# A change to a kernel

A Trainium2 kernel in raw Bass for eight cores. Each change is traced through the code before it is run; then its result is given, and at the end why.

## The inputs

From the reference program:

~~~python
D_MODEL = 4096
BATCH = 4
SEQ = 2048
DEPTH = 1
SGU_WIDTH = D_MODEL
SGU_GROUPS = 16
SGU_GROUP_DIM = SGU_WIDTH // SGU_GROUPS
CHUNK = 128
DIFF_HEADS = 16
DIFF_HEAD_DIM = D_MODEL // (2 * DIFF_HEADS)
DIFF_V_DIM = 2 * DIFF_HEAD_DIM
DIFF_QK_WIDTH = DIFF_HEADS * 2 * DIFF_HEAD_DIM
DIFF_WIDTH = DIFF_HEADS * DIFF_V_DIM
Q_BLOCK = 128
D_FF = 11008
CONV_WIDTH = 3
EPS = 1e-6
NEG_INF = -1e30
IN_SPLITS = (SGU_WIDTH, SGU_WIDTH, DIFF_QK_WIDTH, DIFF_QK_WIDTH, DIFF_WIDTH, SGU_WIDTH, DIFF_WIDTH)
IN_WIDTH = sum(IN_SPLITS)
kernel_name = "hybrid_sgu_diffattn_convffn_adaln"
def setup_inputs(seed: int = 0) -> dict:
    key = jax.random.key(seed)
    ks = jax.random.split(key, 24)
    L, D, F = DEPTH, D_MODEL, D_FF
    nrm = lambda k, shape, s: jax.random.normal(k, shape, jnp.float32) * s
    return {
        "x": nrm(ks[0], (BATCH, SEQ, D), 1.0),
        "c": nrm(ks[1], (BATCH, D), 1.0),
        "w_ada": nrm(ks[2], (L, D, 6 * D), 0.5 * D ** -0.5),
        "b_ada": nrm(ks[3], (L, 6 * D), 0.02),
        "norm1_g": 1.0 + nrm(ks[4], (L, D), 0.02),
        "norm2_g": 1.0 + nrm(ks[5], (L, D), 0.02),
        "w_in": nrm(ks[6], (L, D, IN_WIDTH), D ** -0.5),
        "sgu_norm_g": 1.0 + nrm(ks[7], (L, SGU_WIDTH), 0.02),
        "w_spatial": nrm(ks[8], (L, SGU_GROUPS, CHUNK, CHUNK), CHUNK ** -0.5),
        "b_spatial": 1.0 + nrm(ks[9], (L, SGU_GROUPS, CHUNK), 0.02),
        "q_norm_g": 1.0 + nrm(ks[10], (L, DIFF_HEAD_DIM), 0.02),
        "k_norm_g": 1.0 + nrm(ks[11], (L, DIFF_HEAD_DIM), 0.02),
        "lambda_q1": nrm(ks[12], (L, DIFF_HEAD_DIM), 0.1),
        "lambda_k1": nrm(ks[13], (L, DIFF_HEAD_DIM), 0.1),
        "lambda_q2": nrm(ks[14], (L, DIFF_HEAD_DIM), 0.1),
        "lambda_k2": nrm(ks[15], (L, DIFF_HEAD_DIM), 0.1),
        "subln_g": 1.0 + nrm(ks[16], (L, DIFF_V_DIM), 0.02),
        "w_out": nrm(ks[17], (L, D, D), D ** -0.5),
        "w_ff_up": nrm(ks[18], (L, D, 2 * F), D ** -0.5),
        "conv_w": nrm(ks[19], (L, CONV_WIDTH, 2 * F), CONV_WIDTH ** -0.5),
        "conv_b": nrm(ks[20], (L, 2 * F), 0.02),
        "w_ff_down": nrm(ks[21], (L, F, D), F ** -0.5),
    }
~~~

## The kernel

This version passes the check below. Parts that the changes do not touch are left out, as marked.

~~~python
import math
from contextlib import ExitStack
import numpy as np
import concourse.bass as bass
import concourse.mybir as mybir
from concourse.bass_utils import run_bass_kernel_spmd
F32 = mybir.dt.float32
BF16 = mybir.dt.bfloat16
I32 = mybir.dt.int32
AF = mybir.ActivationFunctionType
ALU = mybir.AluOpType
AX = mybir.AxisListType
# ... lines 13 to 16 left out
def tiles_of(n, tw):
    return [(t0, min(tw, n - t0)) for t0 in range(0, n, tw)]
def even_tiles(n, mx):
    k = -(-n // mx)
    out, t = [], 0
    for i in range(k):
        w = n // k + (1 if i < n % k else 0)
        out.append((t, w))
# ... lines 25 to 35 stand in the diff
        self.NALI = max([256] + [r.nali for r in self.roles])
        o, n = {}, 0
        for name, w in [("ali", self.NALI), ("subg", 256), ("cT", self.FC), ("bada", 6 * self.FC), ("n1g", self.FC), ("n2g", self.FC),
                        ("sgug", self.FC), ("qg", 1), ("kg", 1), ("lam", 4), ("eps", 1),
                        ("convw", 3 * 2 * self.FFC), ("convb", 2 * self.FFC)]:
            o[name] = (n, w)
            n += w
        self.coff, self.NCST = o, n
class Role:
    def __init__(self, c, half):
        self.half = half
        if half == 0:
            self.ctx, self.base, self.lt, self.qo, self.nq, self.no, self.halo = 0, 0, c.CUT, 0, c.CUT, c.CUT, 0
        else:
            self.ctx, self.base, self.lt = c.BASE, c.BASE, c.S - c.BASE
            self.halo = 2
            self.qo = c.CUT - 2 - c.BASE
            self.nq, self.no = c.S - c.CUT + 2, c.S - c.CUT
        self.lk = self.base + self.lt
        self.nkb = -(-self.lk // 128)
        self.lb0 = self.base // 128
        self.nlb = self.nkb - self.lb0
        self.qblocks = []
        for b in range(self.nlb):
            s, e = max(b * 128, self.qo), min(b * 128 + 128, self.lt)
            self.qblocks.append((self.lb0 + b, s - b * 128, e - s, s - self.qo))
        self.nali = c.H * self.nkb
        self.ltiles = even_tiles(self.lt, 512)
        self.qtiles = even_tiles(self.nq, 512)
        self.otiles = even_tiles(self.no, 512)
    def rows(self, kb):
        return min(128, self.lk - kb * 128)
class Sem:
    def __init__(self, h, name):
        self.h, self.name, self.count = h, name, 0
class SemPool:
    def __init__(self, nc, stack):
        self.nc, self.stack, self.h = nc, stack, []
# ... lines 74 to 77 left out
class Buf:
    __slots__ = ("name", "last_w", "readers", "over")
    def __init__(self, name, over=()):
        self.name, self.last_w, self.readers, self.over = name, None, {}, list(over)
class Op:
    __slots__ = ("eng", "fns", "deps", "sem", "val", "needs_sig", "is_dma", "idx")
class Prog:
    ENG = ("pe", "act", "dve", "pool", "sp")
    def __init__(self, pool):
        self.pool, self.nsem = pool, 0
        self.q = {e: [] for e in self.ENG}
        self.nops = 0
# ... lines 90 to 93 left out
    dsem = sem
    def op(self, eng, fns, reads=(), writes=(), dsem=None, deps=(), acc=False):
        if callable(fns):
            fns = [fns]
        o = Op()
        o.eng, o.fns, o.is_dma = eng, fns, dsem is not None
        o.sem = o.val = None
        o.needs_sig = False
        o.idx = self.nops
        self.nops += 1
        dd = {id(d): d for d in deps if d is not None}
        for b in reads:
            if b.last_w is not None:
                dd[id(b.last_w)] = b.last_w
        for b in writes:
            for ob in b.over:
                if ob.last_w is not None:
                    dd[id(ob.last_w)] = ob.last_w
                for r in ob.readers.values():
                    dd[id(r)] = r
            b.over = []
            if b.last_w is not None and not (acc and b.last_w.eng == eng and not b.last_w.is_dma):
                dd[id(b.last_w)] = b.last_w
            for r in b.readers.values():
                dd[id(r)] = r
        o.deps = list(dd.values())
        for d in o.deps:
            d.needs_sig = True
        key = ("dma", o.idx) if o.is_dma else eng
        for b in reads:
            b.readers[key] = o
        for b in writes:
            b.last_w = o
            b.readers = {}
        if o.is_dma:
            o.sem = dsem
            dsem.count += 16 * len(fns)
            o.val = dsem.count
            o.needs_sig = True
        self.q[eng].append(o)
        return o
# ... lines 135 to 169 left out
class Arena:
    def __init__(self, ap, lo, hi):
        self.ap, self.top, self.hi = ap, lo, hi
    def alloc(self, shape, dt):
        n = 1
        for s in shape[1:]:
            n *= s
        words = n if dt != BF16 else (n + 1) // 2
        off = self.top
        self.top += words
        assert self.top <= self.hi, f"arena overflow {self.top} > {self.hi}"
        v = self.ap[:, off:off + words]
        if dt != F32:
            v = v.bitcast(dt)[:, 0:n]
        if len(shape) == 3:
            v = v.rearrange("p (a b) -> p a b", a=shape[1])
        elif len(shape) == 4:
            v = v.rearrange("p (a b c) -> p a b c", a=shape[1], b=shape[2])
        return v
class Ring:
    def __init__(self, P, A, name, n, shape, dt, dma=False, over=(), views=None):
        self.v = views or [A.alloc(shape, dt) for _ in range(n)]
        self.b = [Buf(f"{name}{i}", over) for i in range(n)]
        self.s = [P.dsem(f"{name}{i}") for i in range(n)] if dma else None
        self.n, self.i = n, 0
    def next(self):
        k = self.i % self.n
        self.i += 1
        return k
class Front:
    def __init__(self, X, dst, Bd, src, tiles, A, nx):
        c, P = X.c, X.P
        self.X, self.dst, self.Bd, self.src, self.tiles, self.FC = X, dst, Bd, src, tiles, c.FC
        tw = max(w for _, w in tiles)
        n = sum(w for _, w in tiles)
        self.xin = Ring(P, A, "fx", nx, [128, tw], F32, dma=True)
        self.sq = Ring(P, A, "fsq", 2, [128, tw], F32)
        self.acc = A.alloc([128, n], F32)
        self.rsb = A.alloc([128, n], F32)
        self.rsT = A.alloc([128, -(-n // 128)], F32)
        nt = len(tiles)
        self.Bacc, self.Brsb, self.BrsT = ([Buf(f"f{k}{i}") for i in range(nt)] for k in "abt")
        self.bufs = self.xin.b + self.sq.b + self.Bacc + self.Brsb + self.BrsT
        self.todo = [(ti, fc) for ti in range(nt) for fc in range(c.FC)]
        self.got = []
# ... lines 215 to 218 left out
    def load(self, fc, a, w):
        k = self.xin.next()
        xv = self.xin.v[k][:, 0:w]
        self.X.P.op("sp", lambda e: e.dma_start(out=xv, in_=self.src[fc * 128:(fc + 1) * 128, a:a + w]), writes=[self.xin.b[k]], dsem=self.xin.s[k])
        return xv, self.xin.b[k]
    def raw(self, ti, fc):
        X, P = self.X, self.X.P
# ... lines 226 to 240 left out
    def roots(self, ti):
        X, P = self.X, self.X.P
        assert X.cur == LNEXP
        a, w = self.tiles[ti]
        D = X.c.D
# ... lines 246 to 258 left out
    def token_sum(self, ti, b, m, o, bk):
        X = self.X
        X.P.op("pe", lambda e: e.matmul(o, lhsT=self.acc[:, b:b + m], rhs=X.ones_f[:, 0:2], start=True, stop=True), reads=[self.Bacc[ti], X.Bones], writes=[X.Bps[bk]], acc=True)
    def invert(self, src, dst, m, bk, B):
        X, P = self.X, self.X.P
# ... lines 264 to 269 left out
    def final(self, ti, fc):
        X, P = self.X, self.X.P
# ... lines 272 to 279 left out
    def gen(self, fn, ti):
        for fc in range(self.FC):
            fn(ti, fc)
            yield
class Ctx:
    def __init__(self, c, r, P, T, arena, AW, ps):
        self.c, self.r, self.P, self.T, self.arena, self.AW, self.ps = c, r, P, T, arena, AW, ps
        self.Bps = [Buf(f"ps{i}") for i in range(8)]
        self.clk = 0.0
        self.delayed = []
        self.pend = set()
        self.bg = None
        self.bg_every = 1e9
        self.bg_last = 0.0
# ... lines 294 to 300 stand in the diff
            due = [d for d in self.delayed if d[0] <= self.clk]
            if not due:
                break
            d = min(due, key=lambda x: (x[0], x[1]))
# ... lines 305 to 309 left out
    def bg_step(self):
        try:
            next(self.bg)
# ... lines 313 to 339 left out
    def force(self, key):
        while key in self.pend:
            d = min(self.delayed, key=lambda x: (x[0], x[1]))
            self.delayed.remove(d)
            self.done(d)
# ... lines 345 to 363 left out
    def mm(self, bk, out, pairs, reads, ncols, sub=4):
        n = len(pairs)
        self.busy.add(bk)
        for s in range(0, n, sub):
            fns = [(lambda e, l=l, rr=rr, i=i: e.matmul(out, lhsT=l, rhs=rr, start=(i == 0), stop=(i == n - 1)))
# ... lines 369 to 373 left out
    def cc(self, name, i=0, w=1):
        o, _ = self.c.coff[name]
        return self.cst[:, o + i:o + i + w]
    def setup(self):
        c, r, P, T = self.c, self.r, self.P, self.T
        FC = c.FC
        AW = self.AW
# ... lines 381 to 402 left out
        P.op("sp", lambda e: e.dma_start(out=self.cst, in_=T["cst"]), writes=[self.Bcst], dsem=P.dsem("cst"))
        idt = P.dsem("id")
        P.op("sp", [lambda e: e.dma_start(out=self.ident, in_=T["msk"][:, 0, :]),
                    lambda e: e.dma_start(out=self.tri, in_=T["msk"][:, 1, :])], writes=[self.Bid], dsem=idt)
# ... lines 407 to 434 left out
    def w_issue(self, now):
        P = self.P
        while self.issued < len(self.stream):
# ... lines 438 to 442 left out
            P.op("pool", lambda e, dst=dst, src=src: e.dma_start(out=dst.rearrange("p a b -> p (a b)"), in_=src),
                 writes=[self.wr.b[k]], dsem=self.wr.s[k])
# ... lines 445 to 447 left out
        self.slot_of, self.before = [], []
# ... lines 449 to 469 left out
        c, P = self.c, self.P
# ... lines 471 to 487 left out
    def fill(self, dst, Bd, src, t0, tiles, A, over, AX1, over1, AX2, over2):
        c, P = self.c, self.P
        FC, D = c.FC, c.D
# ... lines 491 to 494 left out
        acc = A.alloc([128, tw_max], F32); Bacc = Buf("acc", over)
        rs = [A.alloc([128, w], F32) for _, w in tiles]
        Brs = [Buf(f"rs{i}", over) for i in range(len(tiles))]
        def load(xin, ti, fc):
# ... lines 499 to 501 left out
            P.op("sp", lambda e: e.dma_start(out=xv, in_=src[fc * 128:(fc + 1) * 128, t0 + a:t0 + a + w]), writes=[xin.b[k]], dsem=xin.s[k])
# ... lines 503 to 524 left out
        def steps(fn, xin):
# ... lines 526 to 538 left out
    def norm_epi(self, bk, o, w, gname, dst, Bdst, after=None, key=None):
        P = self.P
        sqb = self.sqb
# ... lines 542 to 566 left out
    def gemm_t(self, wv, wb, hb, Bh, htiles, lt, epi, span=None):
        lo, hi = span or (0, lt)
# ... lines 569 to 575 left out
    def mixer(self):
        c, r, P, T = self.c, self.r, self.P, self.T
        D, H, FC = c.D, c.H, c.FC
        W = lambda kind, h: T["w_in"][kind * (D // 256) + h]
        OU, OVA, OQ, OK, OVB, OGA, OGB = range(7)
        LT, NQ = r.lt, r.nq
        hloc = Arena(self.arena, self.R2, self.R1).alloc([128, FC, LT], BF16)
        A1 = Arena(self.arena, self.R1, self.WR0)
        ada_late = [self.ada_unit(part, p) for part in (2, 3, 4, 5) for p in range(D // 256)]
        hold = min(6, len(ada_late))
        ada_hold = ada_late[len(ada_late) - hold:]
        ada_late = ada_late[:len(ada_late) - hold]
# ... lines 588 to 594 stand in the diff
        else:
            n0, src = r.ctx, T["x_ctx"]
            hx = A1.alloc([128, FC, n0], BF16)
            AF1 = Arena(self.arena, self.R2, self.R1)
        tiles0 = tiles_of(n0, 384)
        NT = len(tiles0)
        B0 = [Buf(f"h{i}") for i in range(NT)]
        fr = Front(self, hx, B0, src, tiles0, AF1, 12)
        st = Ring(P, A1, "st", 4 if r.half else 12, [128, 512 if r.half else 256], BF16, dma=True)
        for k in range(3, 5):
            self.wr.v.append(AF1.alloc([128, FC, 256], BF16))
            self.wr.b.append(Buf(f"w{k}"))
            self.wr.s.append(P.dsem(f"w{k}"))
        over1 = fr.bufs + st.b + self.wr.b[3:]
# ... lines 609 to 615 left out
        units = [scale_unit(p, u) for p, u in enumerate(scale)]
        def v_raw(h, wv, wb, span):
            def epi(b, m, bk, o):
                ti = b * 128 // 384
                self.force(("rs", ti))
# ... lines 621 to 627 stand in the diff
                self.bg_drain()
                if ti + 1 < NT:
                    self.bg_set(fr.gen(fr.raw, ti + 1), 0.85 * ng * -(-w // 128) * blk)
                for h, (wv, wb) in enumerate(held):
                    v_raw(h, wv, wb, (a, a + w))
        def v_last(held):
            P.op("dve", lambda e: e.tensor_copy(out=self.shb, in_=self.modT[:, 0:FC]), reads=[self.Bmod[0]], writes=[self.Bshb])
            fr.again()
            for ti, (a, w) in enumerate(tiles0):
                for i, (wv, wb) in enumerate(held):
                    v_raw(H - ng + i, wv, wb, (a, a + w))
# ... lines 639 to 653 left out
        else:
# ... lines 655 to 657 left out
            Bh = [Buf(f"h{i}", gone) for i in range(len(ftiles))]
            self.sqb = Ring(P, A1, "sqb", 2, [128, 512], BF16)
            self.rq = Ring(P, A1, "rq", 1, [128, 512], F32)
            q1, q2 = self.fill(hloc, Bh, T["x_loc"], 0, ftiles, A1, [], Arena(self.arena, self.R2, self.R1), gone,
                               Arena(self.arena, self.WR0 + 2 * self.SW, self.MID), [self.wr.b[2]])
            for b in Bh:
# ... lines 664 to 670 stand in the diff
                    x()
                    yield
            def k_ctx(h, wv, wb, tiles):
                def epi(l, t0, w, bk, o):
# ... lines 675 to 681 stand in the diff
                for ti, t in enumerate(tiles0):
                    if ti == NT - 1:
                        self.bg_drain()
                    for h, (wv, wb) in enumerate(held):
                        k_ctx(h, wv, wb, [t])
                if H > nk:
                    span = (H - nk) * 2 * FC * sum(w / 2.4 + 2.5 for _, w in ctt)
                    self.bg_set(fill_gen(), span * 0.9 / len(fills))
            nk = min(2, ng)
            units += self.together([(W(OK, h), None, 2, None, 2) for h in range(nk)], k_first)
            for h in range(nk, H):
                units.append((W(OK, h), lambda wv, wb, h=h: k_ctx(h, wv, wb, ctt), 2, None, 2))
# ... lines 694 to 707 stand in the diff
                dv = self.vst.v[k][0:m, :]
# ... lines 709 to 715 stand in the diff
                if ti == len(ftiles) - 1:
                    self.bg_drain()
                if ti == 0:
                    va_bufs()
                for h, (wv, wb) in enumerate(held):
                    va(h, wv, wb, (a, a + w))
# ... lines 722 to 725 left out
        for h in range(h0, H):
            def cva(wv, wb, h=h):
# ... lines 728 to 732 left out
                if h == H - 1:
                    self.tab(LNEXP)
                    P.op("dve", lambda e: e.tensor_reduce(out=self.sst, in_=self.ssq, axis=AX.X, op=ALU.add), reads=[self.Bssq], writes=[self.Brv])
                    P.op("act", lambda e: e.activation(out=self.sst, in_=self.sst, func=AF.Ln, bias=self.cc("eps"), scale=1.0 / D),
                         reads=[self.Bcst], writes=[self.Brv])
                    P.op("act", lambda e: e.activation(out=self.rvA, in_=self.sst, func=AF.Exp, scale=-0.5), writes=[self.Brv])
            if r.half == 1 and h < 2:
                units.append((W(OVA, h), cva, 2 if h == 0 else (2,), None, 0 if h else 2))
            else:
                seq.append((W(OVA, h), cva, True))
        hd = {}
# ... lines 744 to 776 stand in the diff
            for k in range(2):
                P.op("dve", lambda e, k=k: e.memset(hd["V"].v[k][:, :, 256:257], 1.0), writes=[hd["V"].b[k]])
        def load_head(h):
            k = h % 2
            KT, V = hd["KT"], hd["V"]
# ... lines 782 to 795 stand in the diff
            for l in range(2):
                self.mm(bk, o[:, l:l + 1], [(wv[:, kc, l * 128:(l + 1) * 128], self.shb[:, kc:kc + 1]) for kc in range(FC)], [wb, self.Bshb], 1, sub=FC)
            bv, dg = self.bv.v[0], self.dg.v[0]
            P.op("dve", lambda e: e.tensor_copy(out=bv, in_=o), reads=[self.Bps[bk]], writes=[self.bv.b[0]])
            for l in range(2):
                P.op("dve", lambda e, l=l: e.tensor_scalar_mul(out=dg[:, l, :], in0=self.ident, scalar1=bv[:, l:l + 1]), reads=[self.bv.b[0], self.Bid], writes=[self.dg.b[0]], acc=True)
            def spread():
                b2 = self.bank()
                o2 = self.ps[:, b2 * 512:b2 * 512 + 256]
                P.op("pe", lambda e: e.matmul(o2, lhsT=self.ones_f, rhs=dg.rearrange("p a b -> p (a b)"), start=True, stop=True), reads=[self.dg.b[0], self.Bones], writes=[self.Bps[b2]])
                P.op("dve", lambda e: e.tensor_scalar_mul(out=self.bl.v[h % 2], in0=o2, scalar1=self.omlam), reads=[self.Bps[b2], self.Blam], writes=[self.bl.b[h % 2]])
                if r.half == 1:
                    P.op("dve", lambda e: e.tensor_copy(out=self.vb.v[0], in_=o2), reads=[self.Bps[b2]], writes=[self.vb.b[0]])
            self.later(2000, spread, ["bias"])
        def load_sgu(h):
            m = r.rows(r.nkb - 1)
            full = r.nlb if m == 128 else r.nlb - 1
# ... lines 813 to 819 stand in the diff
        for j, (g, o, w, q0) in enumerate(r.qblocks):
            if w == 128 and groups and len(groups[-1]) < 4 and r.qblocks[groups[-1][0]][2] == 128:
                groups[-1].append(j)
            else:
                groups.append([j])
        def sgu_items(h):
            wsT = self.wsT
            P.op("dve", lambda e: e.tensor_tensor(out=wsT.v[0], in0=wsT.v[0], in1=self.tri, op=ALU.mult), reads=[self.Bid], writes=[wsT.b[0]])
            for j in range(r.nlb):
                m = r.rows(r.lb0 + j)
                P.op("dve", lambda e, j=j, m=m: e.tensor_scalar_mul(out=self.wsj.v[j][0:m, :], in0=wsT.v[0][0:m, :], scalar1=self.rvA[0:m, j:j + 1]),
# ... lines 831 to 836 left out
        def sgu_group(h, js, e2):
            nb = len(js)
            g, o, w, q0 = r.qblocks[js[0]]
            bk = self.bank()
            pv = self.ps[:, bk * 512:bk * 512 + nb * w]
            fns = []
            for i, j in enumerate(js):
                m = r.rows(r.lb0 + j)
                fns.append(lambda e, i=i, j=j, m=m: e.matmul(pv[:, i * w:(i + 1) * w], lhsT=hd["vA"].v[0][0:m, j, e2 * 128:(e2 + 1) * 128],
                                                             rhs=self.wsj.v[j][0:m, o:o + w], start=True, stop=True))
            P.op("pe", fns, reads=[hd["vA"].b[0]] + [self.wsj.b[j] for j in js], writes=[self.Bps[bk]])
            mx = self.mix.next()
            mv = self.mix.v[mx][:, 0:nb * w]
            P.op("dve", lambda e: e.scalar_tensor_tensor(out=mv.rearrange("p (a b) -> p a b", a=nb), in0=pv.rearrange("p (a b) -> p a b", a=nb),
                                                         scalar=self.cc("sgug", 2 * h + e2), in1=self.bsp.v[0][:, None, o:o + w].to_broadcast([128, nb, w]),
                                                         op0=ALU.mult, op1=ALU.add), reads=[self.Bps[bk], self.bsp.b[0], self.Bcst], writes=[self.mix.b[mx]])
            sl = slice(q0, q0 + nb * w)
# ... lines 854 to 860 stand in the diff
            BK, BV, BQ = hd["KT"].b[k], hd["V"].b[k], hd["QT"].b[k]
            pts = {}
# ... lines 863 to 895 stand in the diff
                O = self.ps[0:w, 6 * 512:8 * 512].rearrange("p (a b) -> p a b", a=2)
                ri = self.rl.next()
                rl, Brl = self.rl.v[ri][0:w, :], self.rl.b[ri]
                P.op("dve", lambda e: e.reciprocal(out=rl[:, 0:2].rearrange("p (a b) -> p a b", a=2), in_=O[:, :, 256:257]), reads=[self.Bps[6], self.Bps[7]], writes=[Brl])
                oi = self.oo.next()
                ov, Bo = self.oo.v[oi][0:w, :], self.oo.b[oi]
                P.op("dve", lambda e: e.scalar_tensor_tensor(out=ov, in0=O[:, 0, 0:256], scalar=rl[:, 0:1], in1=self.bl.v[h % 2][0:w, :], op0=ALU.mult, op1=ALU.add),
                     reads=[self.Bps[6], Brl, self.bl.b[h % 2]], writes=[Bo])
                P.op("dve", lambda e: e.tensor_tensor(out=rl[:, 1:2], in0=rl[:, 1:2], in1=self.neglam[0:w, :], op=ALU.mult), reads=[self.Blam], writes=[Brl])
                P.op("dve", lambda e: e.scalar_tensor_tensor(out=ov, in0=O[:, 1, 0:256], scalar=rl[:, 1:2], in1=ov, op0=ALU.mult, op1=ALU.add),
                     reads=[self.Bps[7], Brl], writes=[Bo])
# ... lines 907 to 914 left out
                def turn():
                    bk = self.bank()
                    tv = self.ps[:, bk * 512:bk * 512 + 128].bitcast(BF16).rearrange("p (a b) -> p a b", a=2)
                    P.op("pe", [(lambda e, e2=e2: e.transpose(tv[:, e2, 0:w], nv[:, e2 * 128:(e2 + 1) * 128], self.ident[0:w, 0:w])) for e2 in range(2)],
                         reads=[self.on.b[ni], self.Bid], writes=[self.Bps[bk]])
                    t2 = self.tmp.next()
                    t3 = self.tmp.v[t2].rearrange("p (a b) -> p a b", a=2)[:, :, 0:w]
                    P.op("dve", lambda e: e.tensor_tensor(out=t3, in0=tv[:, :, 0:w], in1=hd["gB"].v[0][:, :, q0:q0 + w], op=ALU.mult),
                         reads=[self.Bps[bk], hd["gB"].b[0]], writes=[self.tmp.b[t2]])
                    yv = hd["yA"].v[0][:, :, q0:q0 + w]
                    P.op("dve", lambda e: e.tensor_tensor(out=yv, in0=t3, in1=yv, op=ALU.add), reads=[self.tmp.b[t2]], writes=[hd["yA"].b[0]])
                    if j == len(r.qblocks) - 1:
                        P.op("sp", lambda e: e.dma_start(out=T["y_s"][h][:, :, 0:NQ], in_=hd["yA"].v[0]), reads=[hd["yA"].b[0]], writes=[self.By[h]], dsem=hd["yA"].s[0])
                self.later(4500, turn, [(id(self.on), ni), "head"])
            scores(0)
            yield
            scores(1)
            yield
            for i in range(len(steps)):
# ... lines 934 to 940 stand in the diff
            yield from sgu_items(h)
            yield from attn_items(h)
        nitems = len(steps) + len(r.qblocks) + 3 + 2 * len(groups)
        win = FC * (2 * sum(w / 2.4 + 2.5 for _, w in r.ltiles) + 2 * sum(w / 2.4 + 2.5 for _, w in r.qtiles) + (r.nlb if r.half else 0) * (256 / 2.4 + 2.5))
        for h in range(H):
# ... lines 946 to 951 stand in the diff
                    self.tab(LNEXP)
                    self.bg_set(bg_items(h - 1), win * 0.94 / nitems)
                def epi(l, t0, w, bk, o):
                    self.norm_epi(bk, o, w, "kg", hd["KT"].v[k][:, l, r.base + t0:r.base + t0 + w], hd["KT"].b[k])
                self.gemm_f(wv, wb, hloc, Bh, ftiles, 0, r.ltiles, epi)
            def cq(wv, wb, h=h, k=k):
                def epi(l, t0, w, bk, o):
                    self.norm_epi(bk, o, w, "qg", hd["QT"].v[k][:, l, t0:t0 + w], hd["QT"].b[k])
# ... lines 960 to 1003 left out
        for i, u in enumerate(ada_hold):
            def pre(i=i):
                if i == 0:
                    self.flush()
                    last_begin()
                    self.load_y(0, H - 1)
                last_steps(nn)()
            units.append((u[0], u[1], 3, pre, 2))
        def last_flush():
            for _ in self.last:
                self.tick(700)
            self.flush()
            self.load_y(H - 1, H)
            self.nbank = 8
        self.hloc_buf = Bh
        self.last_flush = last_flush
        return units
    def load_y(self, h0, h1):
        c, r, P = self.c, self.r, self.P
        if h0 == 0:
            self.hy = Arena(self.arena, self.R2, self.R1).alloc([128, c.FC, r.nq], BF16)
            self.Bhy = [Buf(f"hy{h}", self.hloc_buf if h == 0 else []) for h in range(c.H)]
        for h in range(h0, h1):
            assert self.By[h].last_w is not None
            P.op("sp", lambda e, h=h: e.dma_start(out=self.hy[:, 2 * h:2 * h + 2, :], in_=self.T["y_s"][h][:, :, 0:r.nq]),
                 reads=[self.By[h]], writes=[self.Bhy[h]], deps=self.hy_deps(), dsem=P.dsem(f"hy{h}"))
# ... lines 1030 to 1034 left out
    def out_proj(self):
        c, r, P, T = self.c, self.r, self.P, self.T
        FC, D, NQ = c.FC, c.D, r.nq
# ... lines 1038 to 1040 left out
        def bufs():
            A = Arena(self.arena, self.R1 + FC * NQ // 2, self.WR0)
            tw = max(w for _, w in r.qtiles)
# ... lines 1044 to 1054 left out
        def load_x(cc, ti):
# ... lines 1056 to 1058 left out
            P.op("sp", lambda e: e.dma_start(out=xv, in_=T["x_loc"][cc * 128:(cc + 1) * 128, r.qo + t0:r.qo + t0 + w]), writes=[xx["x"].b[xi]], dsem=xx["x"].s[xi])
            return xi, xv, xx["x"].b[xi]
        def block(wv, wb, l, cc, ti, t0, w):
# ... lines 1062 to 1068 left out
            for h in range(c.H):
                fns = [(lambda e, kc=kc: e.matmul(o, lhsT=wv[:, kc, l * 128:(l + 1) * 128], rhs=self.hy[:, kc, t0:t0 + w], start=(kc == 0), stop=(kc == FC - 1)))
# ... lines 1071 to 1076 left out
            P.op("sp", lambda e: e.dma_start(out=T["x1_s"][cc * 128:(cc + 1) * 128, t0:t0 + w], in_=xv), reads=[xb], writes=[Bx1[cc][ti]], dsem=xx["x"].s[xi])
# ... lines 1078 to 1104 left out
    def norm2_bufs(self, xx):
        c, r, P, T = self.c, self.r, self.P, self.T
        FC, D, NQ = c.FC, c.D, r.nq
        self.h2 = Arena(self.arena, self.R1, self.WR0).alloc([128, FC, NQ], BF16)
        self.Bh2 = [Buf(f"h2_{i}", self.head_all) for i in range(len(r.qtiles))]
        tw = max(w for _, w in r.qtiles)
        A = Arena(self.arena, self.WR0 + 2 * self.SW, self.MID)
# ... lines 1112 to 1121 left out
        def load(ti, t0, w, fc):
            k = xr.next()
            xv = xr.v[k][:, 0:w]
            P.op("sp", lambda e: e.dma_start(out=xv, in_=T["x1_s"][fc * 128:(fc + 1) * 128, t0:t0 + w]), reads=[self.Bx1[fc][ti]], writes=[xr.b[k]], dsem=xr.s[k])
# ... lines 1126 to 1131 left out
        def steps(ti):
# ... lines 1133 to 1148 left out
    def up_proj(self):
        c, r, P, T = self.c, self.r, self.P, self.T
        FC, FFC, NQ, NO = c.FC, c.FFC, r.nq, r.no
# ... lines 1152 to 1155 left out
        lo, hi = self.SMALL, self.R1
# ... lines 1157 to 1162 left out
        def bufs():
            A = Arena(self.arena, hi - tail_words, hi)
# ... lines 1165 to 1208 left out
        def rest(ch, dsts):
# ... lines 1210 to 1216 left out
            else:
                ks = bb["st"].next()
                P.op("dve", lambda e: e.tensor_tensor(out=bb["st"].v[ks], in0=sg.v[0], in1=cv.v[0], op=ALU.mult), reads=[sg.b[0], cv.b[0]], writes=[bb["st"].b[ks]])
                P.op("sp", lambda e: e.dma_start(out=T["act_s"][ch][:, 0:NO], in_=bb["st"].v[ks]), reads=[bb["st"].b[ks]], writes=[self.Bas[ch]], dsem=bb["st"].s[ks])
# ... lines 1221 to 1240 left out
    def down(self):
        c, r, P, T = self.c, self.r, self.P, self.T
        FC, FFC, NO = c.FC, c.FFC, r.no
        self.nbank = 8
        tw = max(w for _, w in r.otiles)
        KG = 11
        lo = self.SMALL
        top = lo + FFC * NO // 2
        regs = [(self.R1 - self.tail_words, self.R1, self.up_bufs + self.up_over), (self.R1, self.R1 + FC * r.nq // 2, self.Bh2),
                (self.R1 + FC * r.nq // 2, self.WR0, self.head_all + self.x_bufs),
                (self.MID, self.AW, [self.Bcst, self.Bones, self.Bid, self.Bsc, self.Brv])]
# ... lines 1252 to 1263 stand in the diff
        for ch in range(FFC):
            kind = (ch in self.pre, tuple(id(b) for b in chunk_bufs(ch, ch + 1)))
            if runs and runs[-1][2] == kind and ch - runs[-1][0] < KG:
                runs[-1][1] = ch + 1
# ... lines 1268 to 1279 left out
        for a, b, _ in runs:
# ... lines 1281 to 1283 left out
            P.op("sp", lambda e, a=a, b=b: e.dma_start(out=self.hb6[:, a:b, :], in_=T["act_s"][a:b].rearrange("k p t -> p k t")[:, :, 0:NO]),
                 reads=[self.Bas[x] for x in range(a, b)], writes=[self.Bpre[x] for x in range(a, b)], deps=deps, dsem=P.dsem(f"al{i}"))
# ... lines 1286 to 1295 left out
        def load_w(k, cc, a, b):
            P.op("pool", lambda e: e.dma_start(out=w6.v[k][:, 0:b - a, :], in_=T["w_down"][cc][:, a:b, :]), writes=[w6.b[k]], dsem=w6.s[k])
        outs = []
        def load_x(cc, t0, w):
            xi = xin.next()
            P.op("sp", lambda e: e.dma_start(out=xin.v[xi][:, 0:w], in_=T["x1_s"][cc * 128:(cc + 1) * 128, r.halo + t0:r.halo + t0 + w]),
                 reads=self.Bx1[cc], writes=[xin.b[xi]], dsem=xin.s[xi])
# ... lines 1303 to 1309 left out
        def store(cc, t0, w, bk, xi):
# ... lines 1311 to 1313 left out
            outs.append(P.op("sp", lambda e: e.dma_start(out=T["outT"][cc * 128:(cc + 1) * 128, t0:t0 + w], in_=xv), reads=[xin.b[xi]], dsem=xin.s[xi]))
# ... lines 1315 to 1336 left out
def build(cfg):
    c = cfg
    D, H, S, F, FC, FFC = c.D, c.H, c.S, c.F, c.FC, c.FFC
# ... lines 1340 to 1342 left out
    NLB = max(r.nlb for r in c.roles)
    NQM = max(r.nq for r in c.roles)
    T = {
# ... lines 1346 to 1357 left out
    with ExitStack() as st:
        AW = 53184
        arena_t = st.enter_context(nc.sbuf_tensor("arena", [128, AW], F32))
        ps_t = st.enter_context(nc.psum_tensor("ps", [128, 4096], F32))
# ... lines 1362 to 1374 left out
        with nc.Block() as block:
            @block.tensor
            def _(e):
                both("pe", e)
            @block.scalar
            def _(e):
                both("act", e)
            @block.vector
            def _(e):
                both("dve", e)
            @block.gpsimd
            def _(e):
                both("pool", e)
            @block.sync
            def _(e):
                both("sp", e)
    return nc
def shared_inputs(cfg, inp):
    c = cfg
    D, H, F, FC, FFC = c.D, c.H, c.F, c.FC, c.FFC
# ... lines 1395 to 1409 left out
def host_inputs(cfg, inp, core):
# ... lines 1411 to 1413 left out
    FC, FFC = c.FC, c.FFC
# ... lines 1415 to 1435 left out
    ali = np.zeros((128, r.nali), np.float64)
# ... lines 1437 to 1442 left out
def assemble(cfg, results):
    c = cfg
    out = np.zeros((c.B, c.S, c.D), np.float32)
    for core, res in enumerate(results):
        b, half = core // 2, core % 2
        lo, hi = (0, c.CUT) if half == 0 else (c.CUT, c.S)
# ... lines 1449 to 1461 left out
~~~

## The check

Each version is built for the chip and then run in the instruction-level simulator with its race detector on. The run must end, and the outputs must be finite and agree with the reference within bounds. A version can fail by a data race, a semaphore race, a deadlock, NaN or inf, wrong values, a read of memory that it has not written, or a refusal by the build. The simulator fills memory that was never written with NaN and refuses most reads of bytes that still belong to an earlier tile. The race detector takes semaphore waits and drains, with what follows from them, as order. Queue order serves between TensorE's matmuls and transposes, except in the row-tile case below; on another engine it does not order a compute instruction's write after an earlier compute instruction's read, whatever the distance. It also counts as data races, when nothing orders them, two engines on one PSUM bank and 32-partition quadrant, reads included; two matmuls from different row tiles of one tiling mode into one bank and quadrant; and two Pool instructions in which different Q7 cores both read or both write the same 16 partitions, the cores being counted from each operand's start partition. A wait on an engine's compute instruction covers its earlier compute instructions. Most reads of SBUF or PSUM bytes last written under another tensor's name are refused, padding included.

## Change 1, to the kernel above

~~~diff
--- before.py
+++ after.py
@@ -25,11 +25,11 @@
         t += w
     return out
 class Cfg:
-    def __init__(self, D=4096, H=16, S=2048, F=11008, B=4, CUT=1120):
+    def __init__(self, D=4096, H=16, S=2048, F=11008, B=4, CUT=1128):
         self.D, self.H, self.S, self.F, self.B, self.CUT = D, H, S, F, B, CUT
         self.FC, self.FFC = D // 128, F // 128
         self.BASE = CUT // 128 * 128
-        assert D == 256 * H and (CUT - self.BASE) % 32 == 0 and CUT > self.BASE
+        assert D == 256 * H and CUT % 2 == 0 and CUT > self.BASE
         self.LMAX = max(CUT, S - self.BASE)
         self.NOMAX = max(CUT, S - CUT)
         self.roles = [Role(self, 0), Role(self, 1)]
@@ -294,7 +294,7 @@
         self.bank_i = 0
         self.bank_use = [-1] * 8
         self.busy = set()
-        self.nbank = 4
+        self.nbank = 8
     def tick(self, ns):
         self.clk += ns
         while True:
@@ -588,7 +588,7 @@
         NP = D // 256
         scale, shift = [self.ada_unit(1, p) for p in range(NP)], [self.ada_unit(0, p) for p in range(NP)]
         ng = 3 if H >= 8 else 1
-        Bvs = [Buf(f"vcs{h}") for h in range(H)]
+        Bvs = [[Buf(f"vcs{h}_{b}") for b in range(-(-r.lk // 128))] for h in range(H)]
         if r.half == 0:
             n0, hx, src = LT, hloc, T["x_loc"]
             AF1 = A1
@@ -621,7 +621,7 @@
                 k = self.take(st)
                 dv = st.v[k][0:m, 0:256]
                 P.op("dve", lambda e: e.tensor_scalar_mul(out=dv, in0=o, scalar1=fr.rsT[0:m, b:b + 1]), reads=[self.Bps[bk], fr.BrsT[ti]], writes=[st.b[k]])
-                P.op("sp", lambda e: e.dma_start(out=T["vc_s"][h][0:m, b, :], in_=dv), reads=[st.b[k]], writes=[Bvs[h]], dsem=st.s[k])
+                P.op("sp", lambda e: e.dma_start(out=T["vc_s"][h][0:m, b, :], in_=dv), reads=[st.b[k]], writes=[Bvs[h][b]], dsem=st.s[k])
             self.gemm_t(wv, wb, hx, B0, tiles0, n0, epi, span)
         def v_first(held):
             for ti, (a, w) in enumerate(tiles0):
@@ -664,7 +664,7 @@
                 b.over += self.fill_bufs
             over1 += self.fill_bufs + Bc + self.sqb.b + self.rq.b
             ctt = even_tiles(r.ctx, 512)
-            Bks = [Buf(f"kcs{h}") for h in range(H)]
+            Bks = [{} for h in range(H)]
             fills = q1 + q2
             def fill_gen():
                 for x in fills:
@@ -675,7 +675,7 @@
                     k = self.take(st)
                     dv = st.v[k][:, 0:w]
                     def after():
-                        P.op("sp", lambda e: e.dma_start(out=T["kc_s"][h][:, l, t0:t0 + w], in_=dv), reads=[st.b[k]], writes=[Bks[h]], dsem=st.s[k])
+                        P.op("sp", lambda e: e.dma_start(out=T["kc_s"][h][:, l, t0:t0 + w], in_=dv), reads=[st.b[k]], writes=[Bks[h].setdefault((l, t0), Buf(f"kcs{h}_{l}_{t0}"))], dsem=st.s[k])
                     self.norm_epi(bk, o, w, "kg", dv, st.b[k], after, (id(st), k))
                 self.gemm_f(wv, wb, hctx, Bc, ctiles, 0, tiles, epi)
             def k_first(held):
@@ -694,14 +694,16 @@
         def va_bufs():
             self.force("norm")
             A = A1 if r.half == 0 else Arena(self.arena, self.R1, self.WR0)
+            self.va_lo = A.top
             ov = [] if r.half == 0 else over1
             self.vst = Ring(P, A, "vst", 12, [128, 256], BF16, dma=True, over=ov)
             self.junk = A.alloc([128, 256], BF16); self.Bjunk = Buf("junk", ov)
             self.ssq = A.alloc([128, r.nlb, H], F32); self.Bssq = Buf("ssq", ov)
             self.sst = A.alloc([128, r.nlb], F32)
+            self.va_hi = A.top
             P.op("dve", lambda e: e.memset(self.ssq, 1.0), writes=[self.Bssq])
             self.tab("gelu_and_others")
-        Bva = [Buf(f"vas{h}") for h in range(H)]
+        Bva = [[Buf(f"vas{h}_{b}") for b in range(r.nlb)] for h in range(H)]
         def va(h, wv, wb, span):
             def epi(b, m, bk, o):
                 k = self.vst.next()
@@ -709,7 +711,7 @@
                 P.op("act", lambda e: e.activation(out=dv, in_=o, func=AF.Gelu), reads=[self.Bps[bk]], writes=[self.vst.b[k]])
                 P.op("act", lambda e: e.activation(out=self.junk[0:m, :], in_=dv, func=AF.Square, accum_out=self.ssq[0:m, b, h:h + 1]),
                      reads=[self.vst.b[k]], writes=[self.Bjunk, self.Bssq])
-                P.op("sp", lambda e: e.dma_start(out=T["vA_s"][h][0:m, b, :], in_=dv), reads=[self.vst.b[k]], writes=[Bva[h]], dsem=self.vst.s[k])
+                P.op("sp", lambda e: e.dma_start(out=T["vA_s"][h][0:m, b, :], in_=dv), reads=[self.vst.b[k]], writes=[Bva[h][b]], dsem=self.vst.s[k])
             self.gemm_t(wv, wb, hloc, Bh, ftiles, LT, epi, span)
         def va_first(held):
             for ti, (a, w) in enumerate(ftiles):
@@ -744,33 +746,38 @@
         def head_bufs():
             va = self.vst.b + [self.Bjunk, self.Bssq, self.Brv]
             A = Arena(self.arena, self.R1, self.WR0)
-            ov = over1 + va
             LK, NKB, NLB = r.lk, r.nkb, r.nlb
-            hd["KT"] = Ring(P, A, "KT", 2, [128, 2, LK], BF16, over=ov)
-            hd["V"] = Ring(P, A, "V", 2, [128, NKB, 258], BF16, over=ov)
-            hd["QT"] = Ring(P, A, "QT", 2, [128, 2, NQ], BF16, over=ov)
-            hd["gB"] = Ring(P, A, "gB", 1, [128, 2, NQ], BF16, over=ov)
-            hd["gA"] = Ring(P, A, "gA", 1, [128, 2, NQ], BF16, over=ov)
-            hd["u"] = Ring(P, A, "u", 1, [128, 2, NQ], BF16, over=ov)
-            hd["yA"] = Ring(P, A, "yA", 1, [128, 2, NQ], BF16, dma=True, over=ov)
-            hd["vA"] = Ring(P, A, "vA", 1, [128, NLB, 256], BF16, dma=True, over=ov)
-            self.pT = Ring(P, A, "pT", 4, [128, 256], BF16, over=ov)
+            def ring(*a, **k):
+                lo = A.top
+                q = Ring(P, A, *a, **k)
+                for b in q.b:
+                    b.over = over1 + (va if lo < self.va_hi and self.va_lo < A.top else [])
+                return q
             tm = max(w for _, w in r.ltiles + r.qtiles)
-            self.sqb = Ring(P, A, "sqb", 2, [128, tm], BF16, over=ov)
-            self.rq = Ring(P, A, "rq", 2, [128, tm], F32, over=ov)
-            self.oo = Ring(P, A, "oo", 2, [128, 256], F32, over=ov)
-            self.on = Ring(P, A, "on", 3, [128, 256], BF16, over=ov)
-            self.tmp = Ring(P, A, "tmp", 2, [128, 256], F32, over=ov)
-            self.wsj = Ring(P, A, "wsj", NLB, [128, 128], BF16, over=ov)
-            self.mix = Ring(P, A, "mix", 2, [128, 512], F32, over=ov)
-            self.wsT = Ring(P, A, "wsT", 1, [128, 128], F32, dma=True, over=ov)
-            self.bsp = Ring(P, A, "bsp", 1, [128, 128], F32, dma=True, over=ov)
-            self.rl = Ring(P, A, "rl", 3, [128, 4], F32, over=ov)
+            hd["gB"] = ring("gB", 1, [128, 2, NQ], BF16)
+            hd["gA"] = ring("gA", 1, [128, 2, NQ], BF16)
+            hd["u"] = ring("u", 1, [128, 2, NQ], BF16)
+            hd["yA"] = ring("yA", 1, [128, 2, NQ], BF16, dma=True)
+            hd["vA"] = ring("vA", 1, [128, NLB, 256], BF16, dma=True)
+            hd["KT"] = ring("KT", 2, [128, 2, LK], BF16)
+            hd["V"] = ring("V", 2, [128, NKB, 258], BF16)
+            hd["QT"] = ring("QT", 2, [128, 2, NQ], BF16)
+            self.pT = ring("pT", 6, [128, 256], BF16)
+            self.sqb = ring("sqb", 2, [128, tm], BF16)
+            self.rq = ring("rq", 2, [128, tm], F32)
+            self.oo = ring("oo", 2, [128, 256], F32)
+            self.on = ring("on", 3, [128, 256], BF16)
+            self.tmp = ring("tmp", 2, [128, 256], F32)
+            self.wsj = ring("wsj", NLB, [128, 128], BF16)
+            self.mix = ring("mix", 2, [128, 512], F32)
+            self.wsT = ring("wsT", 1, [128, 128], F32, dma=True)
+            self.bsp = ring("bsp", 1, [128, 128], F32, dma=True)
+            self.rl = ring("rl", 3, [128, 4], F32)
+            self.bl = ring("bl", 2, [128, 256], F32)
+            self.vb = ring("vb", 1, [128, 256], F32)
+            self.dg = ring("dg", 1, [128, 2, 128], F32)
+            self.bv = ring("bv", 1, [128, 2], F32)
             self.s_kv = [P.dsem("kv0"), P.dsem("kv1")]
-            self.bl = Ring(P, A, "bl", 2, [128, 256], F32, over=ov)
-            self.vb = Ring(P, A, "vb", 1, [128, 256], F32, over=ov)
-            self.dg = Ring(P, A, "dg", 1, [128, 2, 128], F32, over=ov)
-            self.bv = Ring(P, A, "bv", 1, [128, 2], F32, over=ov)
             self.head_all = [b for v in hd.values() for b in v.b]
             for q in (self.pT, self.sqb, self.rq, self.oo, self.on, self.tmp, self.wsj, self.mix, self.wsT, self.bsp, self.rl, self.bl, self.vb, self.dg, self.bv):
                 self.head_all += q.b
@@ -782,14 +789,14 @@
             if r.half == 1:
                 P.op("sp", [lambda e: e.dma_start(out=KT.v[k][:, :, 0:r.ctx], in_=T["kc_s"][h]),
                             lambda e: e.dma_start(out=V.v[k][:, 0:r.lb0, 0:256], in_=T["vc_s"][h][:, 0:r.lb0, :])],
-                     reads=[Bks[h], Bvs[h]], writes=[KT.b[k], V.b[k]], dsem=self.s_kv[k])
+                     reads=list(Bks[h].values()) + Bvs[h], writes=[KT.b[k], V.b[k]], dsem=self.s_kv[k])
                 return
             m = r.rows(r.nkb - 1)
             full = r.nkb if m == 128 else r.nkb - 1
             fns = [lambda e: e.dma_start(out=V.v[k][:, 0:full, 0:256], in_=T["vc_s"][h][:, 0:full, :])]
             if full < r.nkb:
                 fns.append(lambda e: e.dma_start(out=V.v[k][0:m, full, 0:256], in_=T["vc_s"][h][0:m, full, :]))
-            P.op("sp", fns, reads=[Bvs[h]], writes=[V.b[k]], dsem=self.s_kv[k])
+            P.op("sp", fns, reads=Bvs[h], writes=[V.b[k]], dsem=self.s_kv[k])
         def v_bias(h, wv, wb):
             bk = self.bank()
             o = self.ps[:, bk * 512:bk * 512 + 2]
@@ -813,7 +820,7 @@
             fns = [lambda e: e.dma_start(out=hd["vA"].v[0][:, 0:full, :], in_=T["vA_s"][h][:, 0:full, :])]
             if full < r.nlb:
                 fns.append(lambda e: e.dma_start(out=hd["vA"].v[0][0:m, full, :], in_=T["vA_s"][h][0:m, full, :]))
-            P.op("sp", fns, reads=[Bva[h]], writes=[hd["vA"].b[0]], dsem=hd["vA"].s[0])
+            P.op("sp", fns, reads=Bva[h], writes=[hd["vA"].b[0]], dsem=hd["vA"].s[0])
             P.op("sp", lambda e: e.dma_start(out=self.wsT.v[0], in_=T["wsT"][h]), writes=[self.wsT.b[0]], dsem=self.wsT.s[0])
             P.op("sp", lambda e: e.dma_start(out=self.bsp.v[0], in_=T["bsp"][h:h + 1, :].to_broadcast([128, 128])), writes=[self.bsp.b[0]], dsem=self.bsp.s[0])
         groups = []
@@ -854,7 +861,7 @@
             P.op("dve", lambda e: e.tensor_tensor(out=mv, in0=mv, in1=hd["u"].v[0][:, e2, sl], op=ALU.mult), reads=[hd["u"].b[0]], writes=[self.mix.b[mx]])
             P.op("dve", lambda e: e.tensor_tensor(out=hd["yA"].v[0][:, e2, sl], in0=mv, in1=hd["gA"].v[0][:, e2, sl], op=ALU.mult),
                  reads=[hd["gA"].b[0], self.mix.b[mx]], writes=[hd["yA"].b[0]], acc=True)
-        steps = [(j, kb) for j, q in enumerate(r.qblocks) for kb in range(q[0] + 1)]
+        steps = [(j, list(range(kb, min(kb + 2, q[0] + 1)))) for j, q in enumerate(r.qblocks) for kb in range(0, q[0] + 1, 2)]
         def attn_items(h):
             k = h % 2
             KT, V, QT = hd["KT"].v[k], hd["V"].v[k], hd["QT"].v[k]
@@ -863,33 +870,35 @@
             def scores(i):
                 if i >= len(steps):
                     return
-                j, kb = steps[i]
+                j, kbs = steps[i]
                 g, o, w, q0 = r.qblocks[j]
-                m = r.rows(kb)
                 sb = 4 + i % 2
                 assert self.cur == LNEXP
-                sv = self.ps[0:m, sb * 512:sb * 512 + 2 * w]
-                P.op("pe", [(lambda e, cm=cm: e.matmul(sv[:, cm * w:(cm + 1) * w], lhsT=KT[:, cm, kb * 128:kb * 128 + m], rhs=QT[:, cm, q0:q0 + w],
-                                                       start=True, stop=True)) for cm in range(2)], reads=[BK, BQ], writes=[self.Bps[sb]])
-                pt = self.pT.next()
-                pts[i] = pt
-                pv = self.pT.v[pt][0:m, 0:2 * w]
-                ai = h * r.nkb + g - kb
-                P.op("act", lambda e: e.activation(out=pv, in_=sv, func=AF.Exp, bias=self.cc("ali", ai)[0:m, :], scale=128.0 ** -0.5),
-                     reads=[self.Bps[sb], self.Bcst], writes=[self.pT.b[pt]])
-                if kb == g:
-                    p3 = pv.rearrange("p (a b) -> p a b", a=2)
-                    P.op("dve", lambda e: e.tensor_tensor(out=p3, in0=p3, in1=self.tri[0:m, None, o:o + w].to_broadcast([m, 2, w]), op=ALU.mult),
-                         reads=[self.Bid], writes=[self.pT.b[pt]])
+                sv = self.ps[:, sb * 512:(sb + 1) * 512]
+                P.op("pe", [(lambda e, t=t, kb=kb, cm=cm: e.matmul(sv[0:r.rows(kb), (2 * t + cm) * w:(2 * t + cm + 1) * w],
+                                                                   lhsT=KT[:, cm, kb * 128:kb * 128 + r.rows(kb)], rhs=QT[:, cm, q0:q0 + w], start=True, stop=True))
+                            for t, kb in enumerate(kbs) for cm in range(2)], reads=[BK, BQ], writes=[self.Bps[sb]])
+                pts[i] = [self.pT.next() for _ in kbs]
+                for t, kb in enumerate(kbs):
+                    m, pt = r.rows(kb), pts[i][t]
+                    pv = self.pT.v[pt][0:m, 0:2 * w]
+                    ai = h * r.nkb + g - kb
+                    P.op("act", lambda e, t=t, m=m, pv=pv, ai=ai: e.activation(out=pv, in_=sv[0:m, 2 * t * w:2 * (t + 1) * w], func=AF.Exp,
+                                                                              bias=self.cc("ali", ai)[0:m, :], scale=128.0 ** -0.5),
+                         reads=[self.Bps[sb], self.Bcst], writes=[self.pT.b[pt]])
+                    if kb == g:
+                        p3 = pv.rearrange("p (a b) -> p a b", a=2)
+                        P.op("dve", lambda e, m=m, p3=p3: e.tensor_tensor(out=p3, in0=p3, in1=self.tri[0:m, None, o:o + w].to_broadcast([m, 2, w]), op=ALU.mult),
+                             reads=[self.Bid], writes=[self.pT.b[pt]])
             def values(i):
-                j, kb = steps[i]
+                j, kbs = steps[i]
                 g, o, w, q0 = r.qblocks[j]
-                m = r.rows(kb)
                 pt = pts.pop(i)
-                P.op("pe", [(lambda e, cm=cm: e.matmul(self.ps[0:w, (6 + cm) * 512:(6 + cm) * 512 + 257], lhsT=self.pT.v[pt][0:m, cm * w:(cm + 1) * w],
-                                                       rhs=V[0:m, kb, 0:257], start=(kb == 0), stop=(kb == g))) for cm in range(2)],
-                     reads=[BV, self.pT.b[pt]], writes=[self.Bps[6], self.Bps[7]], acc=True)
-                if kb == g:
+                P.op("pe", [(lambda e, p=p, kb=kb, cm=cm: e.matmul(self.ps[0:w, (6 + cm) * 512:(6 + cm) * 512 + 257], lhsT=self.pT.v[p][0:r.rows(kb), cm * w:(cm + 1) * w],
+                                                                   rhs=V[0:r.rows(kb), kb, 0:257], start=(kb == 0), stop=(kb == g)))
+                            for p, kb in zip(pt, kbs) for cm in range(2)],
+                     reads=[BV] + [self.pT.b[p] for p in pt], writes=[self.Bps[6], self.Bps[7]], acc=True)
+                if kbs[-1] == g:
                     tail(j)
             def tail(j):
                 g, o, w, q0 = r.qblocks[j]
@@ -934,7 +943,7 @@
                 values(i)
                 scores(i + 2)
                 yield
-                if steps[i][1] == r.qblocks[steps[i][0]][0]:
+                if steps[i][1][-1] == r.qblocks[steps[i][0]][0]:
                     yield
         self.By = [Buf(f"ys{h}") for h in range(H)]
         def bg_items(h):
@@ -946,6 +955,9 @@
             k = h % 2
             def ck(wv, wb, h=h, k=k):
                 if h == 0:
+                    self.nbank = 4
+                    for b in range(4, 8):
+                        self.force(("ps", b))
                     head_bufs()
                 load_head(h)
                 if h > 0:
@@ -1252,12 +1264,13 @@
         regs += [(self.WR0 + k * self.SW, self.WR0 + (k + 1) * self.SW, [self.wr.b[k]]) for k in range(3)]
         def dead(x, y):
             return [b for (p, q, bs) in regs if p < y and x < q for b in bs]
-        A = Arena(self.arena, max(top, self.AW - (4 * KG * 64 + 5 * tw)), self.AW)
+        nx = min(5, (self.AW - top - 4 * KG * 64) // tw)
+        A = Arena(self.arena, max(top, self.AW - (4 * KG * 64 + nx * tw)), self.AW)
         w6 = Ring(P, A, "w6", 4, [128, KG, 128], BF16, dma=True)
         for k in range(4):
             w6.b[k].over = dead(A.top - (4 - k) * KG * 64, A.top - (3 - k) * KG * 64)
         x0 = A.top
-        xin = Ring(P, A, "x6", 5, [128, tw], F32, dma=True, over=dead(x0, self.AW))
+        xin = Ring(P, A, "x6", nx, [128, tw], F32, dma=True, over=dead(x0, self.AW))
         def chunk_bufs(a, b):
             return dead(lo + a * NO // 2, lo + b * NO // 2)
         runs = []
~~~

### Trace

1. The hunks, in order.
 - `Cfg`: CUT goes from 1120 to 1128 and the alignment assert is loosened to `CUT % 2 == 0`.
 - `Ctx`: `nbank` is 8 from the start.
 - `Bvs`, `Bks`, `Bva`: one Buf per DRAM block instead of one per head, with their writers and readers.
 - `va_bufs`: records `va_lo` and `va_hi`.
 - `head_bufs`: new ring order, pT 4 to 6, `va` dependencies only for overlapping rings.
 - `scores`/`values`: two key blocks per step, score banks 4 and 5, value banks 6 and 7.
 - `ck` at h == 0: `nbank = 4`, then forces banks 4 to 7.
 - `down`: x6 depth becomes `nx`.

2. Shapes. Half 0: lt = nq = no = 1128, nkb = 9, last block rows 1128-1024 = 104. Half 1: BASE = 1024, lt = 1024, qo = 1128-2-1024 = 102, nq = 922, no = 920. Its first qblock is (8, 102, 26, 0) and the next has q0 = 26. `even_tiles(1128,512)` gives three of 376; 922 gives 461 twice. Front tiles in half 0 are 384, 384, 360, so the last token block has m = 104.

3. Does a size that is no multiple of 32 break an operand? Operands of 104 or 26 partitions start at partition 0. The PE transpose writes `tv[:, e2, 0:w]` in bf16 with w = 26, 104 or 128. The Trainium skill's PSUM page says 2-byte transposes write pairs as words; even runs at starts 0 and 128 are whole words. Every w is even, which is what the new assert secures. The transpose with K = 26 starts at row 0, so no second row tile of its mode appears. The odd `t0` of 461 is still a multiple of the bf16 element size. Closed.

4. Score steps. Half 0, j = 0: [0]. j = 8: [0,1], [2,3], [4,5], [6,7], [8]. Half 1, j = 0, g = 8: likewise, ending in [8]. The last g = 15 ends in [14,15]. Columns reach (2*1+1+1)*128 = 512, exactly one bank. The 104-row key block is kb = 8, alone in its step, and matmul, Exp and mask all use `r.rows(kb)`. The four `start=True` matmuls fill disjoint columns and accumulate nothing across one another, so cleared bits do no harm.

5. Can PE overwrite a score bank while ACT still reads it? Two Exp ops read `self.Bps[sb]`; `readers["act"]` keeps only the second. The next scores op on that bank waits for it, and a wait on the second covers the first. Exp waits for the whole PE op. No other engine touches the bank. Closed for the collision too.

6. pT ring. scores(0) takes 0,1; scores(1) takes 2,3; values(0) reads 0,1; scores(2) takes 4,5; values(1); scores(3) takes 0,1. At most four are live, and slot reuse waits for the PE reader through `pT.b`. On the diagonal the mask is the DVE last writer, and `values` depends on every `pT.b[p]`. Lambda defaults bind t, kb, cm, p, m, pv, ai, p3; the others belong to one call.

7. Accumulation. The order is kb0/bank6, kb0/bank7, kb1/bank6, kb1/bank7. `start=(kb == 0)` happens once per bank and j, and `stop` at kb == g. The tail triggers on `kbs[-1] == g`. The next j's start waits for the DVE readers because `acc=True` drops only the same-engine writer. `attn_items` still yields 2 + len(steps) + len(qblocks).

8. DRAM Bufs. The chain of write-after-write waits between stores disappears. Does the load still see every store? `reads=list(Bks[h].values()) + Bvs[h]` and `reads=Bva[h]` name each block's Buf. A Buf with no writer (half 1, Bvs blocks 8 to 15) adds nothing. Half 0 has nine Bufs for b = 0..8. The dictionary is filled when the delayed `after()` runs; `self.force("norm")` in `va_bufs` precedes `ck`, and its matching key is in omitted norm_epi lines. Missing it would also have left the passing code's `Bks[h].last_w` incomplete.

9. Could a store semaphore be met by two increments now? A slot's second store needs the new data, whose writer waits for the first store as reader of `st.b[k]` or `vst.b[k]`. One increment of 16 per slot is thus in flight, as the Trainium skill's DMA page asks. Closed.

10. Narrowed `over`. `ring` takes `lo` before allocation and compares [lo, A.top) with [va_lo, va_hi). In half 1, va starts at R1 and takes 1536+128+64+8 words: ssq is [8,16] F32 = 128 words, so the total is really 1536+128+128+8 = 1800. gB (0-922) and gA (922-1844) overlap and keep `va`; u does not. `sst` lies inside the interval and is guarded by Brv. `over1` stays on every ring. Half 0 uses A1 after Front's areas, with the interval taken from the real top. Whether lines 655 to 657 put anything else in A1 is not visible.

11. Banks. Early phases now rotate over 8. At `ck` h = 0, `nbank = 4` comes first, so closures run by `force(("ps", b))` draw banks below 4. Attention starts only at h = 1. Matmul-to-reader order is held by `Bps` for all eight. The body of `bank()` and the exact delayed key are left out, but eight-bank use already exists in `last_flush` and `down`.

12. Head space. Half 1, words: 3688+1024+4096+4128+1844+768+512+1024+512+384+512+512+1024+256+12+512+256+256+2 = 21322. With nq = 930 and pT 4 it was 21322+48-256 = 21114, so growth is 208 words (832 bytes). Half 0 needs 18696. R1 and WR0 are defined in omitted lines, so the limits cannot be formed. The same holds for out_proj's area after `FC * NQ // 2`, which loses at least 128 words in half 0 if its limits stand still.

13. `down`, half 0. hb6 needs 86*564 = 48504 words; 53184-48504-2816 = 1864 minus SMALL. The old version fitted 5*374 = 1870 into 53184-48160-2816 = 2208 minus SMALL, so SMALL is at most 338. The remainder is then at least 1526 and nx = 4 (1504 words). Half 1 keeps 5. The arena's start and x6's `dead(x0, self.AW)` follow. Do five x tiles ever live at once? The calls of `load_x` are in omitted lines; slot reuse after an issued store is guarded by `xin.b`, but a load issued ahead of a store not yet issued would not be.

14. Weighing. The riskiest new access is the load of vA, V and K blocks from DRAM after their stores lost the chain; it closes at `reads=list(Bks[h].values()) + Bvs[h]` and `reads=Bva[h]`. The paired scores close through Bps and pT. What remains is space in unseen arenas and the depth-4 x ring. No printed line leads to a failure, so a pass is forecast.

Verdict before the run: it passes the check (chance of passing: 82 in 100).

### Result

The version passed the check. It also gave the right result on a Trainium2 chip.

## Why change 1 passed

A near version failed with a data race:

~~~text
PsumBankConflict: PSUM bank conflict (core 0): Activation READ(ps) and the earlier PE WRITE(ps) both use PSUM bank 4, partitions 0-31, and nothing orders them: the earlier instruction is PE instruction #13221 and engine Activation is only synchronized with PE instructions through #13215.
Prior Instruction I-77219 :  PE Matmult out=[dt.float32@ps_set+2432:[[4096, 128], [1, 128]]] in=[dt.bfloat16@arena_set+58360:[[106368, 128], [1, 128]], dt.bfloat16@arena_set+49076:[[106368, 128], [1, 128]]] start_tensor_calc=True stop_tensor_calc=True tile_size=(128, 128) tile_position=(0, 0)  update:S[s99]++1
[cut]
~~~

From that version to this one (the hunks that bear on the fault; 5 others are left out):

~~~diff
--- before.py
+++ after.py
@@ -782,5 +782,4 @@
             for q in (self.pT, self.sqb, self.rq, self.oo, self.on, self.tmp, self.wsj, self.mix, self.wsT, self.bsp, self.rl, self.bl, self.vb, self.dg, self.bv):
                 self.head_all += q.b
-            self.Bsc4 = [Buf(f"sc{i}", [self.Bps[4 + i // 2]]) for i in range(4)]
             for k in range(2):
                 P.op("dve", lambda e, k=k: e.memset(hd["V"].v[k][:, :, 256:257], 1.0), writes=[hd["V"].b[k]])
@@ -872,31 +871,33 @@
                 if i >= len(steps):
                     return
-                j, kb = steps[i]
+                j, kbs = steps[i]
                 g, o, w, q0 = r.qblocks[j]
-                m = r.rows(kb)
-                sb = i % 4
+                sb = 4 + i % 2
                 assert self.cur == LNEXP
-                sv = self.ps[0:m, 2048 + sb * 256:2048 + sb * 256 + 2 * w]
-                P.op("pe", [(lambda e, cm=cm: e.matmul(sv[:, cm * w:(cm + 1) * w], lhsT=KT[:, cm, kb * 128:kb * 128 + m], rhs=QT[:, cm, q0:q0 + w],
-                                                       start=True, stop=True)) for cm in range(2)], reads=[BK, BQ], writes=[self.Bsc4[sb]])
-                pt = self.pT.next()
-                pts[i] = pt
-                pv = self.pT.v[pt][0:m, 0:2 * w]
-                ai = h * r.nkb + g - kb
-                P.op("act", lambda e: e.activation(out=pv, in_=sv, func=AF.Exp, bias=self.cc("ali", ai)[0:m, :], scale=128.0 ** -0.5),
-                     reads=[self.Bsc4[sb], self.Bcst], writes=[self.pT.b[pt]])
-                if kb == g:
-                    p3 = pv.rearrange("p (a b) -> p a b", a=2)
-                    P.op("dve", lambda e: e.tensor_tensor(out=p3, in0=p3, in1=self.tri[0:m, None, o:o + w].to_broadcast([m, 2, w]), op=ALU.mult),
-                         reads=[self.Bid], writes=[self.pT.b[pt]])
+                sv = self.ps[:, sb * 512:(sb + 1) * 512]
+                P.op("pe", [(lambda e, t=t, kb=kb, cm=cm: e.matmul(sv[0:r.rows(kb), (2 * t + cm) * w:(2 * t + cm + 1) * w],
+                                                                   lhsT=KT[:, cm, kb * 128:kb * 128 + r.rows(kb)], rhs=QT[:, cm, q0:q0 + w], start=True, stop=True))
+                            for t, kb in enumerate(kbs) for cm in range(2)], reads=[BK, BQ], writes=[self.Bps[sb]])
+                pts[i] = [self.pT.next() for _ in kbs]
+                for t, kb in enumerate(kbs):
+                    m, pt = r.rows(kb), pts[i][t]
+                    pv = self.pT.v[pt][0:m, 0:2 * w]
+                    ai = h * r.nkb + g - kb
+                    P.op("act", lambda e, t=t, m=m, pv=pv, ai=ai: e.activation(out=pv, in_=sv[0:m, 2 * t * w:2 * (t + 1) * w], func=AF.Exp,
+                                                                              bias=self.cc("ali", ai)[0:m, :], scale=128.0 ** -0.5),
+                         reads=[self.Bps[sb], self.Bcst], writes=[self.pT.b[pt]])
+                    if kb == g:
+                        p3 = pv.rearrange("p (a b) -> p a b", a=2)
+                        P.op("dve", lambda e, m=m, p3=p3: e.tensor_tensor(out=p3, in0=p3, in1=self.tri[0:m, None, o:o + w].to_broadcast([m, 2, w]), op=ALU.mult),
+                             reads=[self.Bid], writes=[self.pT.b[pt]])
             def values(i):
-                j, kb = steps[i]
+                j, kbs = steps[i]
                 g, o, w, q0 = r.qblocks[j]
-                m = r.rows(kb)
                 pt = pts.pop(i)
-                P.op("pe", [(lambda e, cm=cm: e.matmul(self.ps[0:w, (6 + cm) * 512:(6 + cm) * 512 + 257], lhsT=self.pT.v[pt][0:m, cm * w:(cm + 1) * w],
-                                                       rhs=V[0:m, kb, 0:257], start=(kb == 0), stop=(kb == g))) for cm in range(2)],
-                     reads=[BV, self.pT.b[pt]], writes=[self.Bps[6], self.Bps[7]], acc=True)
-                if kb == g:
+                P.op("pe", [(lambda e, p=p, kb=kb, cm=cm: e.matmul(self.ps[0:w, (6 + cm) * 512:(6 + cm) * 512 + 257], lhsT=self.pT.v[p][0:r.rows(kb), cm * w:(cm + 1) * w],
+                                                                   rhs=V[0:r.rows(kb), kb, 0:257], start=(kb == 0), stop=(kb == g)))
+                            for p, kb in zip(pt, kbs) for cm in range(2)],
+                     reads=[BV] + [self.pT.b[p] for p in pt], writes=[self.Bps[6], self.Bps[7]], acc=True)
+                if kbs[-1] == g:
                     tail(j)
             def tail(j):
~~~

The easiest place to break is the pair of score banks. PE fills one while ACT runs Exp on the other, and each bank now holds up to 512 fp32 columns from two key blocks. Three things keep this right: `sb = 4 + i % 2`, the single `writes=[self.Bps[sb]]` on all of a step's matmuls, and `reads=[self.Bps[sb], self.Bcst]` on each Exp. Every Exp waits for the whole PE op, and the next scores op on that bank waits for the last Exp.

The near version gave each half bank its own Buf: `sb = i % 4`, `2048 + sb * 256`, `writes=[self.Bsc4[sb]]`. The message's matmul writes at 2432 = 2048 + 256 + 128, so it is `sb` 1, `cm` 1, in bank 4. The ACT read is not located within the bank; it is likely the Exp of `sb` 0, the other half of that bank. That Exp waits only for its own Buf, which fits ACT being synchronized through #13215 while the writer is #13221.

The rule is stated by the check and by the Trainium skill's PSUM page: two engines on one bank and quadrant need an order, even at disjoint columns. The page measured such pairs as collisions on trn2. No run shows the near version on a chip.

The trace in hindsight. The forecast was right. Step 5 decided it: one Buf per bank orders PE and ACT both ways. Step 14 ranks the DRAM loads as riskier, though the near failure lies in the score banks.

Step 6, "scores(0) takes 0,1", is false for half 0: its first step is `[0]`, so slot 0 only, and scores(1) takes 1,2. It is true for half 1, and the bound of four live slots stands.

The recounts hold: 1800, 21322, 208, 18696, 1504 and `nx` = 4.

Steps 8, 10, 11, 12 and 13 lean partly on left-out lines: the `norm_epi` key, lines 655 to 657, `bank()`, the arena limits and the calls of `load_x`. The pass settles the head and out_proj space and the four-deep x6 ring for this configuration.

To carry over. When score tiles are packed into a PSUM bank that one engine fills and another drains, check that dependencies are tracked per whole bank, not per column range, in both directions.
